# PE instruction stream of the mixer's branch projections: an additional fp32 matmul into a branch bank in the gate/branch loop

A Trainium2 kernel in raw Bass, reviewed for correctness before it was run.

## The reference

~~~python
import math
import jax, jax.numpy as jnp
from jax import lax
import numpy as np
D_MODEL = 1024
BATCH = 1
SEQ = 256
DEPTH = 2
D_FF = 2816
MLA_HEADS = 4
MLA_Q_LORA = 384
MLA_KV_LORA = 256
MLA_NOPE = 128
MLA_ROPE = 64
MLA_V = 128
MLA_W = MLA_HEADS * MLA_V
MLSTM_HEADS = 4
MLSTM_DH = 128
MLSTM_W = MLSTM_HEADS * MLSTM_DH
MLSTM_CONV = 4
RET_HEADS = 4
RET_DH = 128
RET_W = RET_HEADS * RET_DH
N_BRANCH = 3
Q_BLOCK = 128
CHUNK = 128
ROPE_THETA = 10000.0
NORM_EPS = 1e-5
NEG_INF = -1e30
DN_ALPHA = (2 * DEPTH) ** 0.25
DN_BETA = (8 * DEPTH) ** -0.25
IN_SPLITS = (MLA_Q_LORA, MLA_KV_LORA, MLA_ROPE,
             MLSTM_W, MLSTM_W, MLSTM_W,
             MLSTM_HEADS, MLSTM_HEADS, MLSTM_W,
             RET_W, RET_W, RET_W, RET_W,
             N_BRANCH * D_MODEL)
IN_COLS = sum(IN_SPLITS)
kernel_name = 'hybrid_mla_mlstm_retention_macaron_deepnorm'
def _split_cols(z, sizes):
    out = []
    start = 0
    for n in sizes:
        out.append(z[..., start:start + n])
        start += n
    return out
def _layer_norm(x, g, b):
    xf = x.astype(jnp.float32)
    mu = jnp.mean(xf, axis=-1, keepdims=True)
    var = jnp.mean(jnp.square(xf - mu), axis=-1, keepdims=True)
    return ((xf - mu) * lax.rsqrt(var + NORM_EPS) * g + b).astype(x.dtype)
def _rms_norm(x, g):
    xf = x.astype(jnp.float32)
    y = xf * lax.rsqrt(jnp.mean(jnp.square(xf), axis=-1, keepdims=True) + NORM_EPS)
    return (y * g).astype(x.dtype)
def _head_norm(x, g, n_heads):
    b, s, w = x.shape
    xf = x.astype(jnp.float32).reshape(b, s, n_heads, w // n_heads)
    mu = jnp.mean(xf, axis=-1, keepdims=True)
    var = jnp.mean(jnp.square(xf - mu), axis=-1, keepdims=True)
    y = ((xf - mu) * lax.rsqrt(var + NORM_EPS)).reshape(b, s, w)
    return (y * g).astype(x.dtype)
def _swiglu(x, w_gate, w_up, w_down):
    return (jax.nn.silu(x @ w_gate) * (x @ w_up)) @ w_down
def _rope(x, pos):
    half = x.shape[-1] // 2
    inv_freq = ROPE_THETA ** (-jnp.arange(half, dtype=jnp.float32) / half)
    ang = pos.astype(jnp.float32)[:, :, None, None] * inv_freq
    cos, sin = jnp.cos(ang), jnp.sin(ang)
    xf = x.astype(jnp.float32)
    x1, x2 = xf[..., :half], xf[..., half:]
    return jnp.concatenate([x1 * cos - x2 * sin, x2 * cos + x1 * sin], axis=-1).astype(x.dtype)
def _causal_dwconv(x, w, b):
    k, c = w.shape
    y = lax.conv_general_dilated(x, w[:, None, :], window_strides=(1,), padding=[(k - 1, 0)],
                                 dimension_numbers=('NWC', 'WIO', 'NWC'), feature_group_count=c)
    return y + b
def _to_chunks(t):
    b, s = t.shape[:2]
    t = t.reshape(b, s // CHUNK, CHUNK, *t.shape[2:])
    return jnp.moveaxis(t, 3, 1)
def _from_chunks(t):
    b, h, nc, l, d = t.shape
    return jnp.moveaxis(t, 1, 3).reshape(b, nc * l, h * d)
def _mla_attention(q_nope, q_rope, k_nope, k_rope, v):
    b, s, h, _ = q_nope.shape
    nb = s // Q_BLOCK
    scale = (MLA_NOPE + MLA_ROPE) ** -0.5
    key_pos = jnp.arange(s)
    def blocks(t):
        return jnp.moveaxis(t.reshape(b, nb, Q_BLOCK, *t.shape[2:]), 1, 0)
    def attend(args):
        qn, qr, blk = args
        sc = (jnp.einsum('bqhd,bkhd->bhqk', qn, k_nope)
              + jnp.einsum('bqhd,bkd->bhqk', qr, k_rope)).astype(jnp.float32) * scale
        q_pos = blk * Q_BLOCK + jnp.arange(Q_BLOCK)
        sc = jnp.where(key_pos[None, :] <= q_pos[:, None], sc, NEG_INF)
        p = jax.nn.softmax(sc, axis=-1).astype(v.dtype)
        return jnp.einsum('bhqk,bkhd->bqhd', p, v)
    out = lax.map(attend, (blocks(q_nope), blocks(q_rope), jnp.arange(nb)))
    return jnp.moveaxis(out, 0, 1).reshape(b, s, h * v.shape[-1])
def _mlstm(q, k, v, i_pre, f_pre):
    d = q.shape[-1]
    q, k, v = _to_chunks(q), _to_chunks(k * (d ** -0.5)), _to_chunks(v)
    ig = _to_chunks(i_pre.astype(jnp.float32))
    lf = _to_chunks(jax.nn.log_sigmoid(f_pre.astype(jnp.float32)))
    g = jnp.cumsum(lf, axis=-1)
    g_last = g[..., -1]
    w_loc = g_last[..., None] - g + ig
    m_loc = jnp.max(w_loc, axis=-1)
    e_loc = jnp.exp(w_loc - m_loc[..., None])
    c_loc = jnp.einsum('bhcl,bhcld,bhcle->bhcde', e_loc, k, v)
    n_loc = jnp.einsum('bhcl,bhcld->bhcd', e_loc, k)
    def step(carry, xs):
        c, n, m = carry
        gl, ml, cl, nl = xs
        m_new = jnp.maximum(gl + m, ml)
        a = jnp.exp(gl + m - m_new)
        bsc = jnp.exp(ml - m_new)
        c_new = a[..., None, None] * c + bsc[..., None, None] * cl
        n_new = a[..., None] * n + bsc[..., None] * nl
        return (c_new, n_new, m_new), (c, n, m)
    bb, hh = q.shape[:2]
    init = (jnp.zeros((bb, hh, d, v.shape[-1]), jnp.float32),
            jnp.zeros((bb, hh, d), jnp.float32),
            jnp.zeros((bb, hh), jnp.float32))
    xs = (jnp.moveaxis(g_last, 2, 0), jnp.moveaxis(m_loc, 2, 0),
          jnp.moveaxis(c_loc, 2, 0), jnp.moveaxis(n_loc, 2, 0))
    _, (c_prev, n_prev, m_prev) = lax.scan(step, init, xs)
    c_prev = jnp.moveaxis(c_prev, 0, 2)
    n_prev = jnp.moveaxis(n_prev, 0, 2)
    m_prev = jnp.moveaxis(m_prev, 0, 2)
    causal = jnp.tril(jnp.ones((CHUNK, CHUNK), dtype=bool))
    log_d = jnp.where(causal, g[..., :, None] - g[..., None, :] + ig[..., None, :], -jnp.inf)
    a_inter = g + m_prev[..., None]
    m_j = jnp.maximum(a_inter, jnp.max(log_d, axis=-1))
    p = jnp.exp(log_d - m_j[..., None])
    e_inter = jnp.exp(a_inter - m_j)
    qk = jnp.einsum('bhcjd,bhcsd->bhcjs', q, k) * p
    num = (jnp.einsum('bhcjs,bhcse->bhcje', qk, v)
           + e_inter[..., None] * jnp.einsum('bhcjd,bhcde->bhcje', q, c_prev))
    den = jnp.sum(qk, axis=-1) + e_inter * jnp.einsum('bhcjd,bhcd->bhcj', q, n_prev)
    h = num / jnp.maximum(jnp.abs(den), jnp.exp(-m_j))[..., None]
    return _from_chunks(h)
def _retention(q, k, v):
    d = q.shape[-1]
    n_heads = q.shape[2]
    log_gamma = jnp.log(1.0 - 2.0 ** (-5.0 - jnp.arange(n_heads, dtype=jnp.float32)))
    q, k, v = _to_chunks(q), _to_chunks(k * (d ** -0.5)), _to_chunks(v)
    idx = jnp.arange(CHUNK, dtype=jnp.float32)
    causal = jnp.tril(jnp.ones((CHUNK, CHUNK), dtype=bool))
    decay = jnp.exp(jnp.where(causal, (idx[:, None] - idx[None, :]) * log_gamma[:, None, None], -jnp.inf))
    intra = jnp.einsum('bhcjs,bhcse->bhcje',
                       jnp.einsum('bhcjd,bhcsd->bhcjs', q, k) * decay[None, :, None], v)
    w_state = jnp.exp((CHUNK - 1 - idx)[None, :] * log_gamma[:, None])
    s_loc = jnp.einsum('hl,bhcld,bhcle->bhcde', w_state, k, v)
    g_chunk = jnp.exp(CHUNK * log_gamma)[None, :, None, None]
    def step(r, s_c):
        return g_chunk * r + s_c, r
    r0 = jnp.zeros((q.shape[0], n_heads, d, v.shape[-1]), jnp.float32)
    _, r_prev = lax.scan(step, r0, jnp.moveaxis(s_loc, 2, 0))
    r_prev = jnp.moveaxis(r_prev, 0, 2)
    xi = jnp.exp((idx + 1.0)[None, :] * log_gamma[:, None])
    inter = xi[None, :, None, :, None] * jnp.einsum('bhcjd,bhcde->bhcje', q, r_prev)
    return _from_chunks(intra + inter)
def _hybrid_mixer(x, pos, w_in, mla_q_norm_g, mla_w_uq, mla_kv_norm_g, mla_w_ukv,
                  mlstm_conv_w, mlstm_conv_b, mlstm_gate_b, mlstm_norm_g, ret_norm_g,
                  w_br_mla, w_br_mlstm, w_br_ret, gate_b, w_out):
    b, s, _ = x.shape
    z = x @ w_in
    (c_q, c_kv, k_r, mq, mk, mv, mi, mf, mo, rq, rk, rv, rg, gl) = _split_cols(z, IN_SPLITS)
    qh = (_rms_norm(c_q, mla_q_norm_g) @ mla_w_uq).reshape(b, s, MLA_HEADS, MLA_NOPE + MLA_ROPE)
    q_nope, q_rope = qh[..., :MLA_NOPE], _rope(qh[..., MLA_NOPE:], pos)
    kv = (_rms_norm(c_kv, mla_kv_norm_g) @ mla_w_ukv).reshape(b, s, MLA_HEADS, MLA_NOPE + MLA_V)
    k_nope, v_mla = kv[..., :MLA_NOPE], kv[..., MLA_NOPE:]
    k_rope = _rope(k_r[:, :, None, :], pos)[:, :, 0, :]
    y_mla = _mla_attention(q_nope, q_rope, k_nope, k_rope, v_mla)
    qk_c = jax.nn.silu(_causal_dwconv(jnp.concatenate([mq, mk], axis=-1), mlstm_conv_w, mlstm_conv_b))
    mq_c, mk_c = qk_c[..., :MLSTM_W], qk_c[..., MLSTM_W:]
    gates = jnp.concatenate([mi, mf], axis=-1) + mlstm_gate_b
    i_pre, f_pre = gates[..., :MLSTM_HEADS], gates[..., MLSTM_HEADS:]
    hs = (b, s, MLSTM_HEADS, MLSTM_DH)
    h_ml = _mlstm(mq_c.reshape(hs), mk_c.reshape(hs), mv.reshape(hs), i_pre, f_pre)
    y_mlstm = jax.nn.sigmoid(mo) * _head_norm(h_ml, mlstm_norm_g, MLSTM_HEADS)
    rs = (b, s, RET_HEADS, RET_DH)
    h_rt = _retention(_rope(rq.reshape(rs), pos), _rope(rk.reshape(rs), pos), rv.reshape(rs))
    y_ret = jax.nn.silu(rg) * _head_norm(h_rt, ret_norm_g, RET_HEADS)
    gate = jax.nn.sigmoid(gl.reshape(b, s, N_BRANCH, D_MODEL) + gate_b)
    merged = (gate[:, :, 0] * (y_mla @ w_br_mla)
              + gate[:, :, 1] * (y_mlstm @ w_br_mlstm)
              + gate[:, :, 2] * (y_ret @ w_br_ret))
    return merged @ w_out
def setup_inputs(seed: int = 0) -> dict:
    key = jax.random.key(seed)
    keys = jax.random.split(key, 32)
    def nrm(i, shape, scale):
        return scale * jax.random.normal(keys[i], shape, dtype=jnp.float32)
    def gain(i, n):
        return 1.0 + nrm(i, (DEPTH, n), 0.02)
    offs = jax.random.randint(keys[1], (BATCH, 1), 0, 4096, dtype=jnp.int32)
    positions = (offs + jnp.arange(SEQ, dtype=jnp.int32)[None, :]).astype(jnp.int32)
    f_bias = jnp.linspace(3.0, 6.0, MLSTM_HEADS, dtype=jnp.float32)[None, :] + nrm(15, (DEPTH, MLSTM_HEADS), 0.1)
    mlstm_gate_b = jnp.concatenate([nrm(14, (DEPTH, MLSTM_HEADS), 0.1), f_bias], axis=-1)
    return {
        'x': nrm(0, (BATCH, SEQ, D_MODEL), 1.0),
        'positions': positions,
        'ffn1_w_gate': nrm(2, (DEPTH, D_MODEL, D_FF), D_MODEL ** -0.5),
        'ffn1_w_up': nrm(3, (DEPTH, D_MODEL, D_FF), D_MODEL ** -0.5),
        'ffn1_w_down': nrm(4, (DEPTH, D_FF, D_MODEL), DN_BETA * D_FF ** -0.5),
        'ln1_g': gain(5, D_MODEL),
        'ln1_b': nrm(6, (DEPTH, D_MODEL), 0.02),
        'w_in': nrm(7, (DEPTH, D_MODEL, IN_COLS), D_MODEL ** -0.5),
        'mla_q_norm_g': gain(8, MLA_Q_LORA),
        'mla_w_uq': nrm(9, (DEPTH, MLA_Q_LORA, MLA_HEADS * (MLA_NOPE + MLA_ROPE)), MLA_Q_LORA ** -0.5),
        'mla_kv_norm_g': gain(10, MLA_KV_LORA),
        'mla_w_ukv': nrm(11, (DEPTH, MLA_KV_LORA, MLA_HEADS * (MLA_NOPE + MLA_V)), MLA_KV_LORA ** -0.5),
        'mlstm_conv_w': nrm(12, (DEPTH, MLSTM_CONV, 2 * MLSTM_W), MLSTM_CONV ** -0.5),
        'mlstm_conv_b': nrm(13, (DEPTH, 2 * MLSTM_W), 0.02),
        'mlstm_gate_b': mlstm_gate_b,
        'mlstm_norm_g': gain(16, MLSTM_W),
        'ret_norm_g': gain(17, RET_W),
        'w_br_mla': nrm(18, (DEPTH, MLA_W, D_MODEL), MLA_W ** -0.5),
        'w_br_mlstm': nrm(19, (DEPTH, MLSTM_W, D_MODEL), MLSTM_W ** -0.5),
        'w_br_ret': nrm(20, (DEPTH, RET_W, D_MODEL), RET_W ** -0.5),
        'gate_b': nrm(21, (DEPTH, N_BRANCH, D_MODEL), 0.02),
        'w_out': nrm(22, (DEPTH, D_MODEL, D_MODEL), DN_BETA * D_MODEL ** -0.5),
        'ln2_g': gain(23, D_MODEL),
        'ln2_b': nrm(24, (DEPTH, D_MODEL), 0.02),
        'ffn2_w_gate': nrm(25, (DEPTH, D_MODEL, D_FF), D_MODEL ** -0.5),
        'ffn2_w_up': nrm(26, (DEPTH, D_MODEL, D_FF), D_MODEL ** -0.5),
        'ffn2_w_down': nrm(27, (DEPTH, D_FF, D_MODEL), DN_BETA * D_FF ** -0.5),
        'ln3_g': gain(28, D_MODEL),
        'ln3_b': nrm(29, (DEPTH, D_MODEL), 0.02),
    }
def reference(x, positions, ffn1_w_gate, ffn1_w_up, ffn1_w_down, ln1_g, ln1_b, w_in,
              mla_q_norm_g, mla_w_uq, mla_kv_norm_g, mla_w_ukv, mlstm_conv_w, mlstm_conv_b,
              mlstm_gate_b, mlstm_norm_g, ret_norm_g, w_br_mla, w_br_mlstm, w_br_ret, gate_b,
              w_out, ln2_g, ln2_b, ffn2_w_gate, ffn2_w_up, ffn2_w_down, ln3_g, ln3_b):
    for l in range(DEPTH):
        x = _layer_norm(DN_ALPHA * x + 0.5 * _swiglu(x, ffn1_w_gate[l], ffn1_w_up[l], ffn1_w_down[l]),
                        ln1_g[l], ln1_b[l])
        mix = _hybrid_mixer(x, positions, w_in[l], mla_q_norm_g[l], mla_w_uq[l], mla_kv_norm_g[l],
                            mla_w_ukv[l], mlstm_conv_w[l], mlstm_conv_b[l], mlstm_gate_b[l],
                            mlstm_norm_g[l], ret_norm_g[l], w_br_mla[l], w_br_mlstm[l], w_br_ret[l],
                            gate_b[l], w_out[l])
        x = _layer_norm(DN_ALPHA * x + mix, ln2_g[l], ln2_b[l])
        x = _layer_norm(DN_ALPHA * x + 0.5 * _swiglu(x, ffn2_w_gate[l], ffn2_w_up[l], ffn2_w_down[l]),
                        ln3_g[l], ln3_b[l])
    return x
_drawn_inputs = setup_inputs
def setup_inputs(seed=0):
    import zlib
    import numpy as np
    out = dict(_drawn_inputs(seed))
    spreads = {}
    factors = {'mla_q_norm_g': 8.0,
     'mla_kv_norm_g': 8.0,
     'mlstm_conv_b': 8.0,
     'mlstm_norm_g': 8.0,
     'ret_norm_g': 8.0,
     'gate_b': 8.0}
    for name, (base, spread) in spreads.items():
        noise = np.random.default_rng([zlib.crc32(name.encode()), seed]).standard_normal(out[name].shape)
        drawn = base * np.exp(spread * noise) if base else spread * noise
        out[name] = __import__('jax').numpy.asarray(drawn.astype(out[name].dtype))
    for name, factor in factors.items():
        out[name] = (out[name] * factor).astype(out[name].dtype)
    return out
~~~

## The kernel before

This version passed the check below.

Parts that the change does not touch are left out, as marked.

~~~python
from contextlib import ExitStack
import concourse.bass as bass
import numpy as np
from concourse import mybir
F32 = mybir.dt.float32
F32R = mybir.dt.float32r
I32 = mybir.dt.int32
ALU = mybir.AluOpType
ACT = mybir.ActivationFunctionType
AX = mybir.AxisListType
P = 128
DEPTH, SEQ, D_MODEL, D_FF = 2, 256, 1024, 2816
TT = SEQ // P
KC = D_MODEL // P
HEADS, DH = 4, 128
ROPE = 64
Q_LORA, KV_LORA = 384, 256
QC, VC = Q_LORA // P, KV_LORA // P
CONV = 4
EPS = 1e-5
ALPHA = (2 * DEPTH) ** 0.25
MLA_SCALE = (DH + ROPE) ** -0.5
HEAD_SCALE = DH ** -0.5
NEG = -1e30
THETA = 10000.0
FB = 256
NF = D_FF // FB
UNIT = 2048
RING = 5
U_FFN = 3 * NF
MIX_FIXED, MIX_LOOP, MIX_OUT = 22, 18, 4
C2 = 228
U_MIX = MIX_FIXED + MIX_LOOP + MIX_OUT
U_LAYER = 2 * U_FFN + U_MIX
FFN_BASE = (0, U_FFN + U_MIX)
MIX_BASE = U_FFN
N_UNITS = DEPTH * U_LAYER
LINE, ROW, SHIFT = 64, 512, 16
C_MQ, C_MV, C_GATES, C_MO = 704, 1728, 2240, 2248
C_RQ, C_RK, C_RV, C_RG, C_GL = 2760, 3272, 3784, 4296, 4808
PARAM_SIZES = dict(ln_g=24, ln_b=24, q_g=QC, kv_g=VC, conv_w=CONV * 8, conv_b=8, ml_g=4, rt_g=4,
                   gate_b=24, i_b=1, f_b=1)
PARAM_AT, NPAR = {}, 0
# ... lines 44 to 46 left out
CONST_SIZES = dict(ident=P, ones=P, mask=384, pmask=384, decay=HEADS * 384, sel=HEADS * P,
                   invf=2, sign=2, eps=2, one=1)
CONST_AT, NCONST = {}, 0
# ... lines 50 to 52 left out
TWO_PI = 2 * np.pi
PI_A = float(np.float32(6.28125))
PI_B = float(np.float32(np.round((TWO_PI - PI_A) * 2 ** 19) / 2 ** 19))
PI_C = float(np.float32(TWO_PI - PI_A - PI_B))
PI_MAX = 3.1415925
ANGLE_STEPS = 12
ROUND = 1.5 * 2.0 ** 23
def constants():
# ... lines 61 to 63 left out
    c[:, at["ident"]:at["ident"] + P] = np.eye(P)
    c[:, at["ones"]:at["ones"] + P] = 1.0
    lower = np.where(i[None, :] <= i[:, None], 0.0, NEG)
    c[:, at["mask"]:at["mask"] + 128] = lower
# ... lines 68 to 85 left out
def build(nc, a):
# ... lines 87 to 98 left out
    def sem(name):
        return ctx.enter_context(nc.semaphore(name))
# ... lines 101 to 109 left out
    xhi, xlo = xpair[:, :, 0, :], xpair[:, :, 1, :]
    xf = sb("xf", [P, KC, SEQ])
    r_rows, r_y, r_b, r_qk, r_rq, r_rk = (region(n) for n in (3072, 24576, 15360, 8192, 4096, 4096))
    r_u2, r_mv = region(22656), region(4 * TT * HEADS * (DH + 1))
# ... lines 114 to 133 left out
    PADW = SEQ + CONV - 1
# ... lines 135 to 180 left out
    ps = ctx.enter_context(nc.psum_tensor("ps", [P, 8, 512], F32))
# ... lines 182 to 184 left out
    def par_col(l, name, n):
        o = PARAM_AT[name] + n
        return par_all[:, l, o:o + 1]
    ident, ones = C("ident"), C("ones")
    square_loaded, const_loaded = sem("square_loaded"), sem("const_loaded")
    x_loaded, out_stored = [sem(f"x_loaded{t}") for t in range(TT)], sem("out_stored")
# ... lines 191 to 265 left out
    MIX_SIZE = ([2048] * 4 + [KC * C2] + [2048] * 4 + [QC * 384] * 2 + [VC * 1024]
# ... lines 267 to 276 left out
    PROJ = ["c0", "c1", "c2", "qk0", "qk1", "qk2", "qk3", "qn0", "qr", "qn1", "kn0", "kn1", "v0", "v1",
            "rq0", "rq1", "rk0", "rk1", "rv0", "rv1", "mo0", "mo1", "rg0", "rg1"]
    SMALL = ["rms", "S0", "S1", "T0", "T1", "pv0", "S2", "S3", "pv1", "T2", "T3", "bc0"]
    BANK = {n: 4 + i % 4 for i, n in enumerate(PROJ)} | {n: i % 4 for i, n in enumerate(SMALL)}
# ... lines 281 to 283 left out
    GATE_BANK, BRANCH_BANK = (4, 5), (6, 7)
    FFN_GATE, FFN_UP, TILE_BANK = 6, 4, (6, 4)
# ... lines 286 to 403 left out
    def _(act):
# ... lines 405 to 450 left out
        def scale_x(stage, t):
            act.wait_ge(rows_turned, half_no(stage, t, 1))
            tok = slice(t * P, (t + 1) * P)
            for k in range(4, KC):
                src = ps[:, 5, (k - 4) * P:(k - 3) * P]
                if stage == 0:
                    last = act.activation(xf[:, k, tok], src, ACT.Copy)
                else:
                    l, w = (stage - 1) // 3, (stage - 1) % 3
                    last = act.activation(xf[:, k, tok], src, ACT.Identity, bias=par_col(l, "ln_b", 8 * w + k),
                                          scale=par_col(l, "ln_g", 8 * w + k))
            last.then_inc(x_upper, 1)
# ... lines 463 to 647 left out
    def _(dve):
# ... lines 649 to 712 left out
        def split_x(stage, t, half):
            part, tok = slice(4 * half, 4 * half + 4), slice(t * P, (t + 1) * P)
            dve.tensor_copy(xhi[:, part, tok], xf[:, part, tok]).then_inc(x_hi, 1)
            dve.wait_ge(x_hi, half_no(stage, t, half))
            dve.tensor_tensor(xlo[:, part, tok], xf[:, part, tok], xhi[:, part, tok].bitcast(F32),
                              ALU.subtract).then_inc(x_ready, 1)
        def scale_x(stage, t):
            dve.wait_ge(rows_turned, half_no(stage, t, 0))
            tok = slice(t * P, (t + 1) * P)
            if stage == 0:
                last = dve.tensor_copy(xf[:, 0:4, tok], ps[:, 4, :].rearrange("p (k n) -> p k n", k=4))
            else:
                l, w = (stage - 1) // 3, (stage - 1) % 3
                for k in range(4):
                    last = dve.tensor_scalar(xf[:, k, tok], ps[:, 4, k * P:(k + 1) * P], par_col(l, "ln_g", 8 * w + k),
                                             par_col(l, "ln_b", 8 * w + k), ALU.mult, ALU.add)
            last.then_inc(x_lower, 1)
# ... lines 730 to 789 left out
        def mixer(l):
# ... lines 791 to 1046 left out
            for b in range(3):
                turn = l * 3 + b
                for h in range(2):
# ... lines 1050 to 1060 left out
                    for c in range(2):
                        part = gate[:, 2 * c:2 * c + 2, :]
                        dst = merged[:, 4 * h + 2 * c:4 * h + 2 * c + 2, :]
                        if b == 0:
                            stt(dst, halves(ps[:, BRANCH_BANK[c], :]), 1.0 / ALPHA, ALU.mult, part, ALU.mult)\
                                .then_inc(branch_added, 1)
                        else:
                            stt(part, halves(ps[:, BRANCH_BANK[c], :]), 1.0 / ALPHA, ALU.mult, part, ALU.mult)\
                                .then_inc(gate_used, 1)
                    for c in range(2):
# ... lines 1071 to 1115 left out
    def _(pe):
# ... lines 1117 to 1141 left out
        def seed(t, half):
            for k in range(4 * half, 4 * half + 4):
                pe.matmul(ps[:, 2 * t + half, (k % 4) * P:(k % 4 + 1) * P], xf[:, k, t * P:(t + 1) * P],
                          ident, is_transpose=True, start=k % 4 == 0, stop=True, skip_group_check=True)
        def features(out, n, width, cols, xh, xl, n_k):
            wh, wl = slot(n, width)
# ... lines 1148 to 1178 left out
        def tokens(k, bank, kk, t_hi, t_lo, start, stop):
            wh, wl = slot(k, D_MODEL)
            cols = slice(512 * (bank % 2), 512 * (bank % 2) + 512)
            for i, (x, w) in enumerate(((t_hi, wh), (t_hi, wl), (t_lo, wh))):
                last = pe.matmul(ps[:, bank, :], x, w[:, kk, cols], start=start and i == 0, stop=stop and i == 2,
                                 skip_group_check=True)
            return last
        def chunks_of(t_hi, t_lo):
# ... lines 1187 to 1190 left out
        def tile_rows(n, t, pick):
            for bank in (2 * t, 2 * t + 1):
                for kk in range(2):
                    last = tokens(n, bank, kk, *pick(kk, t), False, True)
            return last
        def last_rows(n, pick, stage):
            for bank in range(4):
                for kk in range(2):
                    if bank == 2 and kk == 0:
                        tile_rows(n - 1, 1, pick[0]).then_inc(w_used, 1)
                        if stage < 3 * DEPTH:
                            turn_rows(stage, 0)
                    last = tokens(n, bank, kk, *pick[1](kk, bank // 2), False, True)
                    if kk == 1 and bank < 3:
                        last.then_inc(y_bank, 1)
# ... lines 1206 to 1295 left out
        def mixer(l):
# ... lines 1297 to 1310 left out
            def mla_scores(h):
                out = ps[:, BANK[f"S{h}"], :]
                for q, (lo_c, hi_c, n) in enumerate(((0, P, P), (P, 3 * P, SEQ))):
                    tok = slice(q * P, (q + 1) * P)
                    pe.matmul(out[:, lo_c:hi_c], q_nope[:, h, tok], k_nope[:, h, 0:n], start=True, stop=False)
                    last = pe.matmul(out[:, lo_c:hi_c], q_rope[:, h, tok], k_rope[:, 0:n], start=False, stop=True)
                last.then_inc(s_done, 1)
            def mla_turn(h):
# ... lines 1319 to 1323 left out
            def values(out, v, h, probs):
                cols = slice(h * DH, (h + 1) * DH)
                pe.matmul(out[:, 0:SEQ], v[:, 0, cols], probs[:, 0:SEQ], start=True, stop=False)
                return pe.matmul(out[:, P:SEQ], v[:, 1, cols], probs[:, SEQ:384], start=False, stop=True)
            def mla_values(p):
                for i in range(2):
                    pe.wait_ge(p_copied, l * 4 + (2 * p + i + 1))
                    last = values(ps[:, BANK[f"pv{p}"], i * SEQ:(i + 1) * SEQ], v_mla, 2 * p + i, pt[:, i, :])
                last.then_inc(mla_done, 1)
            def token_values(outs, weights, v):
                pe.matmul(outs[0], weights[:, 0:P], v[0], start=True, stop=True)
                pe.matmul(outs[1], weights[:, P:SEQ], v[0], start=True, stop=False)
                return pe.matmul(outs[1], weights[:, SEQ:384], v[1], start=False, stop=True)
            def ret_values(p):
                for i in range(2):
                    pe.wait_ge(rt_probs, l * 4 + (2 * p + i + 1))
                    outs = [ps[:, BANK[f"rpv{p}"], (2 * i + t) * DH:(2 * i + t + 1) * DH] for t in range(TT)]
                    cols = slice((2 * p + i) * DH, (2 * p + i + 1) * DH)
                    last = token_values(outs, pt[:, i, :], [rv[:, t, cols] for t in range(TT)])
                last.then_inc(rt_summed, 1)
            def key_scores(job, q, k, h):
                out = ps[:, BANK[job], :]
                pe.matmul(out[:, 0:SEQ], k[:, h, 0:P], q[:, h, :], start=True, stop=True)
                return pe.matmul(out[:, SEQ:384], k[:, h, P:SEQ], q[:, h, P:SEQ], start=True, stop=True)
            def ml_scores(h):
                key_scores(f"mS{h}", ml_qk[:, 0:4, :], ml_qk[:, 4:8, :], h).then_inc(ml_scored, 1)
            def ret_scores(h):
                key_scores(f"rS{h}", rq, rk, h).then_inc(rt_scored, 1)
            def ml_values(h):
                outs = [ps[:, BANK[f"mpv{h}"], t * SEQ:t * SEQ + DH + 1] for t in range(TT)]
                pe.wait_ge(ml_probs, l * 4 + (h + 1))
                token_values(outs, sc[:, h % 2, :], [ml_v[:, t, h, :] for t in range(TT)]).then_inc(ml_summed, 1)
            def spread(p):
                pe.wait_ge(zeros_ready, 1)
                for i in range(2):
                    last = pe.matmul(ps[:, BANK[f"bc{p}"], i * SEQ:(i + 1) * SEQ], C("sel", P, (2 * p + i) * P),
                                     rows_all[:, 0:SEQ], start=True, stop=True)
                last.then_inc(bc_done, 1)
            def head_turn(n):
                pe.wait_ge(h_ready, l * 4 + (n + 1))
                for k in range(4):
                    last = pe.transpose(ps[:, BANK[f"hT{n}"], k * P:(k + 1) * P], hn[:, n, k * DH:(k + 1) * DH], ident)
                last.then_inc(h_turned, 1)
            def first_values(t, half):
                out, kks, first = ps[:, BANK[f"mv{t}"], :], range(4 * half, 4 * half + 4), 4 * half
                wh, wl = slot(m0 + half, 512)
                pe.wait_ge(w_lo, done_no(m0 + half))
                pe.wait_ge(x_hi, half_no(stage, t, half))
                tile_pass(out, wh, xhi, t, kks, first, start=half == 0)
                if t == 0 and half == 1:
                    turn_rows(stage, 1)
                pe.wait_ge(x_ready, half_no(stage, t, half))
                tile_pass(out, wh, xlo, t, kks, first)
                return tile_pass(out, wl, xhi, t, kks, first, stop=half == 1)
            first_values(0, 0)
            first_values(0, 1)
            first_values(1, 0).then_inc(w_used, 1)
            first_values(1, 1).then_inc(w_used, 1)
            project(2, "c0")
            project(3, "c1")
            pe.wait_ge(w_lo, done_no(m0 + 4))
            pe.wait_ge(v_copied, l * 6 + 1)
            features(ps[:, BANK["c2"], 0:SEQ], m0 + 4, C2, slice(0, P), x_h, x_l, KC)
            last = features(ps[0:C2 - P, BANK["c2"], SEQ:], m0 + 4, C2, slice(P, C2), x_h, x_l, KC)
            last.then_inc(w_used, 1)
            pe.wait_ge(v_copied, l * 6 + 2)
            project(5, "qk0")
            pe.wait_ge(lat_added, l * 3 + 3)
            pe.matmul(ps[:, BANK["rms"], 0:SEQ], ones, lat_sq[:, 0, :], start=True, stop=True)
            pe.matmul(ps[:, BANK["rms"], SEQ:], ones, lat_sq[:, QC, :], start=True, stop=True).then_inc(lat_summed, 1)
            pe.wait_ge(lat_copied, l * 3 + 1)
            project(6, "qk1")
            pe.wait_ge(lat_copied, l * 3 + 2)
            project(7, "qk2")
            pe.wait_ge(f_pre, l + 1)
            project(8, "qk3")
            pe.wait_ge(lat_lo, l + 1)
            q_h, q_l = latent(0)
            for i in range(2):
                k = m0 + 9 + i
                pe.wait_ge(w_lo, done_no(k))
                if i == 0:
                    pe.wait_ge(conv_copied, l * 4 + 2)
                else:
                    pe.wait_ge(conv_copied, l * 4 + 3)
                two_chunks(BANK[f"qn{i}"], k, 384, QC, q_h, q_l)
                features(ps[:, BANK["qr"], i * SEQ:(i + 1) * SEQ], k, 384, slice(2 * P, 3 * P), q_h, q_l, QC)\
                    .then_inc(w_used, 1)
            k = m0 + 11
            k_h, k_l = latent(QC)
            pe.wait_ge(w_lo, done_no(k))
            for i in range(2):
                if i == 0:
                    pe.wait_ge(conv_copied, l * 4 + 4)
                else:
                    pe.wait_ge(q_copied, l * 2 + 1)
                for c in range(2):
                    last = features(ps[:, BANK[f"kn{i}"], c * SEQ:(c + 1) * SEQ], k, 1024,
                                    slice(256 * (2 * i + c), 256 * (2 * i + c) + P), k_h, k_l, VC)
            last.then_inc(k_done, 1)
            wv = [t.rearrange("p k (h n) -> p k h n", n=256) for t in slot(k, 1024)]
            for t in (1, 0):
                if t == 0:
                    pe.wait_ge(rot_copied, l * 6 + 2)
                else:
                    pe.wait_ge(q_copied, l * 2 + 2)
                tok = slice(t * P, (t + 1) * P)
                for kk in range(VC):
                    last = tile3(ps[:, BANK[f"v{t}"], :], lhi[:, QC + kk, tok], llo[:, QC + kk, tok],
                                 wv[0][:, kk, :, P:256], wv[1][:, kk, :, P:256], kk == 0, kk == VC - 1)
            last.then_inc(w_used, 1)
            pe.wait_ge(rotated, l * 6 + 2)
            pe.wait_ge(k_copied, l * 2 + 1)
            mla_scores(0)
            mla_scores(1)
            project(12, "rq0")
            mla_turn(0)
            pe.wait_ge(lat_std, l + 1)
            mla_turn(1)
            pe.wait_ge(k_copied, l * 2 + 2)
            project(13, "rq1")
            pe.wait_ge(s_masked, l * 4 + 1)
            mla_values(0)
            pe.wait_ge(s_masked, l * 4 + 2)
            mla_scores(2)
            pe.wait_ge(p_copied, l * 4 + 1)
            mla_scores(3)
            pe.wait_ge(v_copied, l * 6 + 3)
            project(14, "rk0")
            pe.wait_ge(y_lo, l * 6 + 1)
            mla_turn(2)
            pe.wait_ge(p_copied, l * 4 + 2)
            pe.wait_ge(floor_ready, l + 1)
            for c, rows in enumerate((row_i, row_m[:, SEQ:])):
                for t in range(TT):
                    pos = (c * TT + t) * HEADS
                    last = pe.matmul(ps[:, BANK["aT"], pos:pos + HEADS], rows[:, t * P:(t + 1) * P],
                                     ident[0:HEADS, 0:HEADS], start=True, stop=True)
            last.then_inc(a_turned, 1)
            pe.wait_ge(s_masked, l * 4 + 3)
            mla_turn(3)
            pe.wait_ge(s_masked, l * 4 + 4)
            spread(0)
            pe.wait_ge(v_copied, l * 6 + 4)
            project(15, "rk1")
            pe.wait_ge(a_copied, l + 1)
            pe.wait_ge(p_copied, l * 4 + 3)
            mla_values(1)
            pe.wait_ge(qk_silu, l * 2 + 2)
            pe.wait_ge(p_copied, l * 4 + 4)
            ml_scores(0)
            ml_scores(1)
            pe.wait_ge(rot_copied, l * 6 + 4)
            values_half(16, ("rv0", "rv1"), 0)
            pe.wait_ge(ones_set, l + 1)
            pe.wait_ge(bc_copied, l * 2 + 1)
            ml_values(0)
            pe.wait_ge(y_lo, l * 6 + 2)
            ml_values(1)
            spread(1)
            values_half(17, ("rv0", "rv1"), 1)
            ml_scores(2)
            pe.wait_ge(bc_copied, l * 2 + 2)
            ml_scores(3)
            pe.wait_ge(rot_copied, l * 6 + 6)
            values_half(18, ("mo0", "mo1"), 0)
            pe.wait_ge(h_scaled, l * 4 + 1)
            ml_values(2)
            pe.wait_ge(h_scaled, l * 4 + 2)
            ml_values(3)
            pe.wait_ge(rotated, l * 6 + 6)
            ret_scores(0)
            ret_scores(1)
            values_half(19, ("mo0", "mo1"), 1)
            pe.wait_ge(h_scaled, l * 4 + 3)
            pe.wait_ge(v_copied, l * 6 + 6)
            ret_values(0)
            ret_scores(2)
            ret_scores(3)
            values_half(20, ("rg0", "rg1"), 0)
            pe.wait_ge(h_scaled, l * 4 + 4)
            ret_values(1)
            values_half(21, ("rg0", "rg1"), 1)
            for b in range(3):
                turn = l * 3 + b
                for h in range(2):
                    for i in range(2):
                        k = m0 + 22 + 6 * b + 3 * h + i
                        pe.wait_ge(w_lo, done_no(k))
                        pe.wait_ge(gates_ready, turn * 4 + (2 + i if h else 1))
                        if b == h == 0:
                            pe.wait_ge(mo_ready, l * 2 + i + 1)
                        two_chunks(GATE_BANK[i], k).then_inc(w_used, 1)
                        if b == 0 and i == 1:
                            head_turn(2 * h)
                            head_turn(2 * h + 1)
                    k = m0 + 24 + 6 * b + 3 * h
                    pe.wait_ge(w_lo, done_no(k))
                    if h and b:
                        pe.wait_ge(gate_used, l * 8 + (4 * b - 2))
                    elif h:
                        pe.wait_ge(branch_added, turn * 4 + 3)
                    else:
                        pe.wait_ge(branch_added, turn * 4 + 1)
                        pe.wait_ge(rg_ready, l * 2 + 2)
                        pe.wait_ge(y_lo, l * 6 + (2 * b + 2))
                    for c in range(4):
                        last = features(ps[:, BRANCH_BANK[c // 2], (c % 2) * SEQ:(c % 2 + 1) * SEQ], k, 512,
                                        slice(c * P, (c + 1) * P), lambda kk: yhi[:, b, kk, :],
                                        lambda kk: ylo[:, b, kk, :], HEADS)
                    last.then_inc(w_used, 1)
            def merged_chunks(i):
                def pick(kk, t):
                    return mhi[:, 2 * i + kk, t * P:(t + 1) * P], mlo[:, 2 * i + kk, t * P:(t + 1) * P]
                return pick
            for i in range(MIX_OUT):
                k = m0 + 40 + i
                pe.wait_ge(w_lo, done_no(k))
                pe.wait_ge(m_lo, l * 4 + (i + 1))
                if i == 0:
                    for t in range(TT):
                        seed(t, 0)
                        seed(t, 1)
                if i < MIX_OUT - 1:
                    last = tile_rows(k, 0, merged_chunks(i))
                if i < MIX_OUT - 2:
                    last = tile_rows(k, 1, merged_chunks(i))
                    last.then_inc(w_used, 1)
            last_rows(k, (merged_chunks(MIX_OUT - 2), merged_chunks(MIX_OUT - 1)), stage + 1)
        pe.wait_ge(square_loaded, 16)
        fill(7)
        turn_rows(0, 0)
        for l in range(DEPTH):
            ffn(l, 0)
            mixer(l)
            ffn(l, 1)
    ctx.close()
def lay_out(inputs):
    a = {n: np.ascontiguousarray(inputs[n]) for n in (
        "x", "positions", "w_in", "mla_w_ukv", "w_out",
        "ffn1_w_gate", "ffn1_w_up", "ffn1_w_down", "ffn2_w_gate", "ffn2_w_up", "ffn2_w_down")}
    a["w_br"] = np.stack([np.asarray(inputs[f"w_br_{n}"]) for n in ("mla", "mlstm", "ret")], axis=1)
    uq = np.asarray(inputs["mla_w_uq"]).reshape(DEPTH, Q_LORA, 2, 2, DH + ROPE)
    a["mla_w_uq"] = np.concatenate([uq[..., :DH].reshape(DEPTH, Q_LORA, 2, 2 * DH),
                                    uq[..., DH:].reshape(DEPTH, Q_LORA, 2, 2 * ROPE)], axis=3)\
        .reshape(DEPTH, Q_LORA, -1)
    ln = [[np.asarray(inputs[f"ln{i}_{c}"]) for c in "gb"] for i in (1, 2, 3)]
    a["ln_rows"] = np.stack([np.stack(pair, axis=1) for pair in ln], axis=1)
    def columns(v):
        return np.asarray(v).reshape(DEPTH, -1, P).transpose(0, 2, 1)
    def rows_as_column(v, row):
        out = np.zeros((DEPTH, P, 1), np.float32)
        out[:, row:row + HEADS, 0] = v
        return out
    gate_b = np.asarray(inputs["mlstm_gate_b"])
    parts = dict(
        ln_g=columns(np.concatenate([g for g, _ in ln], axis=1)),
        ln_b=columns(np.concatenate([b for _, b in ln], axis=1)),
        q_g=columns(inputs["mla_q_norm_g"]), kv_g=columns(inputs["mla_kv_norm_g"]),
        conv_w=columns(np.asarray(inputs["mlstm_conv_w"]).reshape(DEPTH, -1)),
        conv_b=columns(inputs["mlstm_conv_b"]),
        ml_g=columns(inputs["mlstm_norm_g"]), rt_g=columns(inputs["ret_norm_g"]),
        gate_b=columns(np.asarray(inputs["gate_b"]).reshape(DEPTH, -1)),
        i_b=rows_as_column(gate_b[:, :HEADS], ROPE), f_b=rows_as_column(gate_b[:, HEADS:], 96))
    assert all(parts[n].shape[2] == s for n, s in PARAM_SIZES.items())
    a["params"] = np.concatenate([parts[n] for n in PARAM_SIZES], axis=2)
    a["consts"] = constants()
    return {n: np.ascontiguousarray(v) for n, v in a.items()}
def kernel(**inputs):
    import concourse.bacc as bacc
    from concourse.bass_utils import run_bass_kernel_spmd
    arrays = lay_out(inputs)
    nc = bacc.Bacc("TRN2", target_bir_lowering=False, num_devices=1)
    a = {n: nc.dram_tensor(n, v.shape, mybir.dt.from_np(v.dtype), kind="ExternalInput").ap()
         for n, v in arrays.items()}
    a["out"] = nc.dram_tensor("out", (1, SEQ, D_MODEL), F32, kind="ExternalOutput").ap()
    build(nc, a)
    r = run_bass_kernel_spmd(nc, [arrays], core_ids=[0])
    return r.results[0]["out"]
~~~

## The change

The change gives TensorE one more matmul in each layer, in the first branch's second half, after the branch banks are free and before the real branch projection starts. It multiplies the constant `ones` block by the first chunk of the resident activations `xf` and writes the product to half of a branch bank, which the projection then overwrites. The purpose is to keep the array occupied at that point in the schedule without touching any result or semaphore.

~~~diff
--- before.py
+++ after.py
@@ -1522,8 +1522,9 @@
                     if h and b:
                         pe.wait_ge(gate_used, l * 8 + (4 * b - 2))
                     elif h:
                         pe.wait_ge(branch_added, turn * 4 + 3)
+                        pe.matmul(ps[:, BRANCH_BANK[0], 0:SEQ], ones, xf[:, 0, :], start=True, stop=True)
                     else:
                         pe.wait_ge(branch_added, turn * 4 + 1)
                         pe.wait_ge(rg_ready, l * 2 + 2)
                         pe.wait_ge(y_lo, l * 6 + (2 * b + 2))
~~~

## The check

The check is the build for the chip, then a run in the instruction-level simulator with its race detector on. The run must end, and the outputs must be finite and agree with the reference within bounds. The ways it can end:

A. it passes
B. a data race: two accesses to the same memory (SBUF, PSUM or DRAM) that nothing orders, a PSUM bank conflict among them
C. a semaphore race: a wait that different increments can meet, or an increment or clear that is not ordered with a wait and can change what the wait sees
D. deadlock or hang: instructions wait on each other for ever, whether the build finds the cycle, the simulator stops, or the run times out
E. NaN or inf turns up in an output or on the way
F. wrong values: finite, but they differ from the reference by more than the check allows
G. a read of memory that was never written or still holds another tile's data, or an access out of bounds
H. the build refuses the kernel: no space, an operand or instruction that the hardware rules do not allow, or a check of the builder such as low-precision accumulation
I. the chip stops the program with an error

## The review, before the run

The added instruction is `pe.matmul(ps[:, BRANCH_BANK[0], 0:SEQ], ones, xf[:, 0, :], start=True, stop=True)`. It runs only for `b == 0`, `h == 1`, so twice in the whole kernel, once per layer. It carries no `then_inc`.

**PSUM target, before the write.** `BRANCH_BANK = (6, 7)`, so the write covers bank 6, columns 0 to 255, on all partitions.
- The previous contents are the `b = 0, h = 0` products. DVE reads them in `stt(dst, halves(ps[:, BRANCH_BANK[c], :]), ...)` with `.then_inc(branch_added, 1)`, once per bank.
- The matmul follows `pe.wait_ge(branch_added, turn * 4 + 3)`.
- The visible waits are one higher than the reads they need: `turn * 4 + 1` guards the first half, before that turn has added anything. An earlier single increment in the omitted lines must supply this offset. Then +3 means that both reads of the first half are done.
- The count need not be trusted on its own. The unchanged `features` call for `c = 0` writes the same bytes right after the same wait, and that version passed. The new write needs no stronger order.
- GATE_BANK is (4, 5), so ACT's gate work is elsewhere. `rg0` and `rg1` used banks 6 and 7, but `rg_ready` was awaited at `h = 0`.

**PSUM target, after the write.** The next writer is the `c = 0` projection, on the same engine.
- The Trainium skill's TensorE page says matmuls start and complete in program order, so the overwrite cannot pass the new product.
- The projection must begin its group with `start`, since this bank already holds written data from the first half. By the skill's PSUM page, such a first matmul clears the written bits for the bank and overwrites, so the sum of `xf` is not added.
- The new group is opened and closed in one instruction, so no group stays pending. The other half of bank 6 and bank 7 have already been read by DVE, so clearing bank 6's bits harms nobody.
- DVE does not see the intermediate product. Its next read waits on the projection's last matmul, through increments that come later in PE order.

**The read of `xf`.** Chunk 0 is written by DVE's `scale_x` for both token tiles.
- DVE's `split_x` then reads it and increments `x_hi`. In this mixer PE has already passed `pe.wait_ge(x_hi, half_no(stage, t, half))` for both values of `t`, so the data is written and ordered.
- The next overwrite is the next stage's `scale_x`, behind `rows_turned`, which later PE transposes raise. `seed` reads the same tensor still later in this mixer, so `xf` must stay intact past this point.

**The read of `ones`.** The `rms` matmul used it earlier in the same mixer, so its load is already ordered before PE.

**Shapes and dtypes.** `ones` is [128, 128], `xf[:, 0, :]` is [128, 256], and the output is [128, 256] fp32 in one bank.
- `seed` already pairs `xf` with `ident`, which comes from the same constant tensor as `ones`. `xhi[...].bitcast(F32)` being subtracted from `xf` also points to plain fp32. No mixed fp32/float32r pair arises.
- 256 columns is below the 512 limit.

**Semaphores and progress.** No increment, wait or clear is added or moved. PE only spends longer, and the instruction waits on nothing new, so no cycle can form.

**Numerics.** The product is a finite column sum of layer-normalised activations, and it is discarded.

**Least trusted place.** The omitted body of `features`: if its first matmul did not set `start`, the new sums would leak into the branch. Bank 6 already holds old products there, so the earlier version would then have failed too. A second small doubt is the group bookkeeping if `features` left its groups open.

Chances: A 95%, B 1.5%, C 0.3%, D 0.4%, E 0.3%, F 1%, G 0.4%, H 1%, I 0.1%.

Forecast: A

## The result

The version passed the check. It also gave the right result on a Trainium2 chip.

## An earlier try

An earlier version of this change failed with a data race:

~~~text
PsumBankConflict: PSUM bank conflict (core 0): PE WRITE(ps) and the earlier DVE READ(ps) both use PSUM bank 2, partitions 0-31, and nothing orders them: the earlier instruction is DVE instruction #357 and engine PE is only synchronized with DVE instructions through #352. Two engines may not access one 2048-byte PSUM bank within the same 32-partition quadrant at the same time, reads included and whether or not their bytes overlap (here partitions 0-127 on DVE and 0-127 on PE): the bank is one single-ported RAM per partition and the hardware does not arbitrate. On trn2 the NEFF runs to completion and NRT reports TRAINIUM_NC_ERROR_TYPE_PSUM_COLLISION (NRT_EXEC_COMPLETED_WITH_ERR, code 1004), a colliding read can return corrupted data and a colliding Activation or DVE write is mostly dropped; measured for every pairing of a PE write, an Activation read or write and a DVE read or write in one block, clean across quadrants and across banks. Order the two with a semaphore wait, or put them on different banks. (neuron-cc's scheduler fences such pairs, in a pass concourse does not run; Tile serializes the accesses to each PSUM bank.)
[cut]
~~~

From that version to this one:

~~~diff
--- before.py
+++ after.py
@@ -1511,26 +1511,25 @@
                         k = m0 + 22 + 6 * b + 3 * h + i
                         pe.wait_ge(w_lo, done_no(k))
                         pe.wait_ge(gates_ready, turn * 4 + (2 + i if h else 1))
                         if b == h == 0:
                             pe.wait_ge(mo_ready, l * 2 + i + 1)
                         two_chunks(GATE_BANK[i], k).then_inc(w_used, 1)
                         if b == 0 and i == 1:
                             head_turn(2 * h)
                             head_turn(2 * h + 1)
-                            if h:
-                                pe.matmul(ps[:, BANK["hT0"], 0:SEQ], ones, xf[:, 0, :], start=True, stop=True)
                     k = m0 + 24 + 6 * b + 3 * h
                     pe.wait_ge(w_lo, done_no(k))
                     if h and b:
                         pe.wait_ge(gate_used, l * 8 + (4 * b - 2))
                     elif h:
                         pe.wait_ge(branch_added, turn * 4 + 3)
+                        pe.matmul(ps[:, BRANCH_BANK[0], 0:SEQ], ones, xf[:, 0, :], start=True, stop=True)
                     else:
                         pe.wait_ge(branch_added, turn * 4 + 1)
                         pe.wait_ge(rg_ready, l * 2 + 2)
                         pe.wait_ge(y_lo, l * 6 + (2 * b + 2))
                     for c in range(4):
                         last = features(ps[:, BRANCH_BANK[c // 2], (c % 2) * SEQ:(c % 2 + 1) * SEQ], k, 512,
                                         slice(c * P, (c + 1) * P), lambda kk: yhi[:, b, kk, :],
                                         lambda kk: ylo[:, b, kk, :], HEADS)
                     last.then_inc(w_used, 1)
~~~

## Why

The change adds one write to bank 6 and two reads. It is safe because it stands between a wait that already freed the bank and a projection that already overwrote it.

**Bank 6 before the write.** DVE reads the first half's products with `stt(dst, halves(ps[:, BRANCH_BANK[c], :]), ...)`, and each read carries `.then_inc(branch_added, 1)`. For `b == 0` the turn is `3 * l`, so PE waits for 3 in layer 0 and 15 in layer 1. The first half waits for 1 and 13.

At `l == 0` the wait for 1 comes before any branch product exists. The version before passed, so one increment must come from lines left out. With that one, the two reads bring the count to 3. Even without this count, the unchanged `features` call for `c = 0` wrote the same bytes after the same wait, and passed under the race detector.

**What the earlier try decides.** There the same product went to `BANK["hT0"]`, right after `head_turn(2 * h + 1)` and ahead of the `branch_added` wait. The tool named bank 2 and said "the earlier instruction is DVE instruction #357 and engine PE is only synchronized with DVE instructions through #352". `head_turn` waits only for `h_ready`, and this did not cover that read.

The fix changed both the bank and the place, so the two runs do not separate the two effects. Writing bank 6 one line higher, before the `branch_added` wait, is not run. By the code it would lose the only shown order against DVE's reads of that bank, and the same kind of conflict could follow, unless a wait whose raiser is left out, such as `w_lo` or `gates_ready`, also covers those reads.

**Bank 6 after the write.** The projection for `c = 0` follows on the same engine and covers the same 256 columns. It must open with a start flag, which sits in the left-out body of `features`. According to the PSUM page of the Trainium skill, such a matmul clears the bank's written bits and overwrites.

All four calls in the `c` loop take the same path. If none of them started a group, the second half would by the written bits add to the first half's products, and the version before would not have passed. This run also came out right, so the column sums do not leak into the branch. Placing the new matmul after the `c` loop, not run, would write over half of the bank's finished result, with no order shown against DVE's read of it.

**The operands.** Chunk 0 of `xf` lies in the half that DVE's `scale_x` writes. PE passed `pe.wait_ge(x_hi, half_no(stage, t, half))` for `half == 0` and both `t` in `first_values`, and `x_hi` rises after `split_x` has read `xf`. The later `seed` calls read `xf` in the same mixer, so it must survive until then. `ones` was used by the `rms` matmul earlier in the layer.

**Progress.** No semaphore line moves, and the new instruction raises nothing, so no wait gains a new dependency.

**What stays open.** The line that supplies the extra `branch_added` increment, the body of `features` and DVE's wait for the projection are left out above. No timing is shown, so whether the added matmul helps the schedule is not settled.

## On a chip

The simulator pass alone would leave open how the real PSUM bank and its written bits behave under this order, but the version also gave the right result on a Trainium2 chip. The tool message says that a bank conflict there can corrupt reads while the program runs to completion, so the order must come from the code, here the `branch_added` wait. The effect on speed is not shown.

## The review in hindsight

The forecast was right. The deciding step was "The unchanged `features` call for `c = 0` writes the same bytes right after the same wait, and that version passed." It replaced a count that depends on left-out lines with a comparison to an access already checked, and it closed the race against DVE.

One argument was thinner than it looked. For the start flag the review said "Bank 6 already holds old products there, so the earlier version would then have failed too." Old data alone does not prove this. A matmul without the flag adds only where the written bit is set, and overwrites where it is clear. The conclusion stands because all four calls in the loop run the same code: if none started a group, no call there would clear the bits that earlier matmuls had set. That step was worth writing out.

## What to carry to other kernels

When an instruction is added that writes PSUM only to be overwritten, look for the wait that frees that bank from its last reader, and place the write between this wait and the next full overwrite on the same engine. Being next to other TensorE work does not by itself order a write against VectorE's use of its bank: the earlier try failed with a bank conflict although it stood directly behind two `head_turn` calls. Then check that the overwriting group starts with the flag that clears the written bits, because otherwise the discarded product could be added to the result. Check also that no other group is still accumulating in that bank, since the added matmul's own start flag clears the written bits of the whole bank on the quadrants it writes.
